# Layer 0's second modulation pass: the third chunk stays on TensorE, the fourth moves to VectorE

A Trainium2 kernel in raw Bass, reviewed for correctness before it was run.

## The reference

~~~python
import jax, jax.numpy as jnp
from jax import lax
import numpy as np
D_MODEL = 1024
BATCH = 1
SEQ = 128
DEPTH = 2
DEC_BATCH = 1
DEC_SEQ = 512
PAST_LEN = 128
GRID_W = 64
HEAD_DIM = 64
N_HEADS = 8
N_KV_HEADS = 2
ATTN_WIDTH = N_HEADS * HEAD_DIM
KV_WIDTH = N_KV_HEADS * HEAD_DIM
POOL_WIDTH = D_MODEL - ATTN_WIDTH
POOL_WINDOWS = (2, 4, 8, 16)
N_POOL_GROUPS = 4
POOL_GROUP_DIM = POOL_WIDTH // N_POOL_GROUPS
IN_WIDTH = ATTN_WIDTH + 2 * KV_WIDTH + POOL_WIDTH
D_FF = 2816
CONV_WIDTH = 3
Q_BLOCK = 128
ROPE_THETA = 10000.0
EPS = 1e-6
N_MOD = 6
kernel_name = 'hybrid_attn_pool_diffusion_trunk'
def rms_norm(x, g):
    xf = x.astype(jnp.float32)
    y = xf * lax.rsqrt(jnp.mean(xf * xf, axis=-1, keepdims=True) + EPS)
    return (y * g.astype(jnp.float32)).astype(x.dtype)
def modulation(cond, w_mod, b_mod):
    m = jax.nn.silu(cond) @ w_mod + b_mod
    return jnp.split(m[:, None, :], N_MOD, axis=-1)
def axial_rope_tables(n_tokens):
    t = jnp.arange(n_tokens)
    row = (t // GRID_W).astype(jnp.float32)
    col = (t % GRID_W).astype(jnp.float32)
    n_freq = HEAD_DIM // 4
    inv = ROPE_THETA ** (-jnp.arange(n_freq, dtype=jnp.float32) / n_freq)
    ang = jnp.concatenate([row[:, None] * inv, col[:, None] * inv], axis=-1)
    return jnp.cos(ang), jnp.sin(ang)
def apply_axial_rope(x, cos, sin):
    b, l, h, d = x.shape
    xf = x.astype(jnp.float32).reshape(b, l, h, 2, 2, d // 4)
    x1, x2 = xf[..., 0, :], xf[..., 1, :]
    c = cos.reshape(l, 1, 2, d // 4)
    s = sin.reshape(l, 1, 2, d // 4)
    out = jnp.stack([x1 * c - x2 * s, x1 * s + x2 * c], axis=-2)
    return out.reshape(b, l, h, d).astype(x.dtype)
def block_attention(q, k, v):
    b, l, h, d = q.shape
    n_blk = l // Q_BLOCK
    grp = h // N_KV_HEADS
    qb = q.reshape(b, n_blk, Q_BLOCK, N_KV_HEADS, grp, d).transpose(1, 0, 2, 3, 4, 5)
    kf = k.astype(jnp.float32)
    vf = v.astype(jnp.float32)
    scale = d ** -0.5
    def one_block(qi):
        s = jnp.einsum('bqkgd,bskd->bkgqs', qi.astype(jnp.float32), kf) * scale
        p = jax.nn.softmax(s, axis=-1)
        return jnp.einsum('bkgqs,bskd->bqkgd', p, vf).astype(q.dtype)
    ob = lax.map(one_block, qb)
    return ob.transpose(1, 0, 2, 3, 4, 5).reshape(b, l, h * d)
def pool_mixer(u, w_pool, pool_scale):
    b, l, _ = u.shape
    ug = u.astype(jnp.float32).reshape(b, l, N_POOL_GROUPS, POOL_GROUP_DIM)
    csum = jnp.pad(jnp.cumsum(ug, axis=1), ((0, 0), (1, 0), (0, 0), (0, 0)))
    t = jnp.arange(l)
    outs = []
    for gi, w in enumerate(POOL_WINDOWS):
        lo = jnp.clip(t - w // 2, 0, l)
        hi = jnp.clip(t + (w - w // 2), 0, l)
        total = csum[:, hi, gi] - csum[:, lo, gi]
        cnt = (hi - lo).astype(jnp.float32)[None, :, None]
        outs.append(total / cnt - ug[:, :, gi])
    pooled = jnp.stack(outs, axis=2)
    mixed = jnp.einsum('blgc,gcd->blgd', pooled, w_pool.astype(jnp.float32))
    return (mixed.reshape(b, l, POOL_WIDTH) * pool_scale).astype(u.dtype)
def conv_ffn(h, w_up, conv_w, conv_b, w_down):
    z = h @ w_up
    zp = jnp.pad(z, ((0, 0), (1, 1), (0, 0)))
    z = zp[:, :-2] * conv_w[0] + zp[:, 1:-1] * conv_w[1] + zp[:, 2:] * conv_w[2] + conv_b
    a, g = jnp.split(z, 2, axis=-1)
    return (jax.nn.silu(a) * g) @ w_down
def mixer_projections(h, w_in, q_norm_g, k_norm_g):
    b, l, _ = h.shape
    proj = h @ w_in
    q, k, v, u = jnp.split(proj, [ATTN_WIDTH, ATTN_WIDTH + KV_WIDTH, ATTN_WIDTH + 2 * KV_WIDTH], axis=-1)
    q = rms_norm(q.reshape(b, l, N_HEADS, HEAD_DIM), q_norm_g)
    k = rms_norm(k.reshape(b, l, N_KV_HEADS, HEAD_DIM), k_norm_g)
    v = v.reshape(b, l, N_KV_HEADS, HEAD_DIM)
    return q, k, v, u
def trunk_layer(x, cond, ctx_k, ctx_v, p):
    sh1, sc1, gt1, sh2, sc2, gt2 = modulation(cond, p['w_mod'], p['b_mod'])
    h = rms_norm(x, p['norm1_g']) * (1.0 + sc1) + sh1
    q, k, v, u = mixer_projections(h, p['w_in'], p['q_norm_g'], p['k_norm_g'])
    if ctx_k is None:
        attn = block_attention(q, k, v)
        new_k, new_v = k, v
    else:
        cos, sin = axial_rope_tables(x.shape[1])
        q = apply_axial_rope(q, cos, sin)
        k = apply_axial_rope(k, cos, sin)
        keys = jnp.concatenate([ctx_k.astype(k.dtype), k], axis=1)
        vals = jnp.concatenate([ctx_v.astype(v.dtype), v], axis=1)
        attn = block_attention(q, keys, vals)
        new_k, new_v = None, None
    pooled = pool_mixer(u, p['w_pool'], p['pool_scale'])
    mix = jnp.concatenate([attn, pooled.astype(attn.dtype)], axis=-1) @ p['w_out']
    x = x + gt1 * mix
    h2 = rms_norm(x, p['norm2_g']) * (1.0 + sc2) + sh2
    x = x + gt2 * conv_ffn(h2, p['w_up'], p['conv_w'], p['conv_b'], p['w_down'])
    return x, new_k, new_v
def setup_inputs(seed: int = 0) -> dict:
    key = jax.random.key(seed)
    ks = jax.random.split(key, 24)
    nrm = jax.random.normal
    f32 = jnp.float32
    d = D_MODEL
    return {
        'x_prompt': nrm(ks[0], (BATCH, SEQ, d), f32),
        'x_sample': nrm(ks[1], (DEC_BATCH, DEC_SEQ, d), f32),
        'cache_k': nrm(ks[2], (DEC_BATCH, DEPTH, PAST_LEN, N_KV_HEADS, HEAD_DIM), f32),
        'cache_v': nrm(ks[3], (DEC_BATCH, DEPTH, PAST_LEN, N_KV_HEADS, HEAD_DIM), f32),
        'c': nrm(ks[4], (DEC_BATCH, d), f32),
        'c_ctx': nrm(ks[5], (d,), f32),
        'w_mod': nrm(ks[6], (DEPTH, d, N_MOD * d), f32) * (0.5 * d ** -0.5),
        'b_mod': nrm(ks[7], (DEPTH, N_MOD * d), f32) * 0.01,
        'norm1_g': 1.0 + 0.05 * nrm(ks[8], (DEPTH, d), f32),
        'w_in': nrm(ks[9], (DEPTH, d, IN_WIDTH), f32) * d ** -0.5,
        'q_norm_g': 1.0 + 0.05 * nrm(ks[10], (DEPTH, HEAD_DIM), f32),
        'k_norm_g': 1.0 + 0.05 * nrm(ks[11], (DEPTH, HEAD_DIM), f32),
        'w_pool': nrm(ks[12], (DEPTH, N_POOL_GROUPS, POOL_GROUP_DIM, POOL_GROUP_DIM), f32) * POOL_GROUP_DIM ** -0.5,
        'pool_scale': 1.0 + 0.05 * nrm(ks[13], (DEPTH, POOL_WIDTH), f32),
        'w_out': nrm(ks[14], (DEPTH, d, d), f32) * d ** -0.5,
        'norm2_g': 1.0 + 0.05 * nrm(ks[15], (DEPTH, d), f32),
        'w_up': nrm(ks[16], (DEPTH, d, 2 * D_FF), f32) * d ** -0.5,
        'conv_w': nrm(ks[17], (DEPTH, CONV_WIDTH, 2 * D_FF), f32) * CONV_WIDTH ** -0.5,
        'conv_b': nrm(ks[18], (DEPTH, 2 * D_FF), f32) * 0.01,
        'w_down': nrm(ks[19], (DEPTH, D_FF, d), f32) * D_FF ** -0.5,
        'final_norm_g': 1.0 + 0.05 * nrm(ks[20], (d,), f32),
    }
def reference(x_prompt, x_sample, cache_k, cache_v, c, c_ctx, w_mod, b_mod, norm1_g, w_in,
              q_norm_g, k_norm_g, w_pool, pool_scale, w_out, norm2_g, w_up, conv_w, conv_b,
              w_down, final_norm_g):
    cond_ctx = c_ctx[None, :]
    xp = x_prompt
    xs = x_sample
    ks_out = []
    vs_out = []
    for i in range(DEPTH):
        p = {'w_mod': w_mod[i], 'b_mod': b_mod[i], 'norm1_g': norm1_g[i], 'w_in': w_in[i],
             'q_norm_g': q_norm_g[i], 'k_norm_g': k_norm_g[i], 'w_pool': w_pool[i],
             'pool_scale': pool_scale[i], 'w_out': w_out[i], 'norm2_g': norm2_g[i],
             'w_up': w_up[i], 'conv_w': conv_w[i], 'conv_b': conv_b[i], 'w_down': w_down[i]}
        xp, k_i, v_i = trunk_layer(xp, cond_ctx, None, None, p)
        ks_out.append(k_i)
        vs_out.append(v_i)
        xs, _, _ = trunk_layer(xs, c, cache_k[:, i], cache_v[:, i], p)
    y_prompt = rms_norm(xp, final_norm_g)
    y_sample = rms_norm(xs, final_norm_g)
    new_cache_k = jnp.stack(ks_out, axis=1)
    new_cache_v = jnp.stack(vs_out, axis=1)
    return (y_prompt, y_sample, new_cache_k, new_cache_v)
_drawn_inputs = setup_inputs
def setup_inputs(seed=0):
    import zlib
    import numpy as np
    out = dict(_drawn_inputs(seed))
    spreads = {}
    factors = {'cache_k': 8.0,
     'cache_v': 6.665,
     'b_mod': 3.696,
     'q_norm_g': 8.0,
     'pool_scale': 3.926,
     'conv_b': 8.0}
    for name, (base, spread) in spreads.items():
        noise = np.random.default_rng([zlib.crc32(name.encode()), seed]).standard_normal(out[name].shape)
        drawn = base * np.exp(spread * noise) if base else spread * noise
        out[name] = __import__('jax').numpy.asarray(drawn.astype(out[name].dtype))
    for name, factor in factors.items():
        out[name] = (out[name] * factor).astype(out[name].dtype)
    return out
~~~

## The kernel before

This version passed the check below.

Parts that the change does not touch are left out, as marked.

~~~python
from contextlib import ExitStack
import numpy as np
import concourse.bass as bass
from concourse import mybir
F32 = mybir.dt.float32
F32R = mybir.dt.float32r
ALU = mybir.AluOpType
ACT = mybir.ActivationFunctionType
AX_X = mybir.AxisListType.X
P = 128
HALF = P // 2
QUAD = 32
EPS = 1e-6
GRID_W = 64
ROPE_THETA = 10000.0
WINDOWS = (2, 4, 8, 16)
PAD = max(WINDOWS) // 2
def ds(start, size):
    return bass.ds(start, size)
def shape_constants(n_prompt, n_sample, head_dim):
    ident = np.eye(P, dtype=np.float32)
    block = np.kron(np.eye(P // head_dim), np.ones((head_dim, head_dim))).astype(np.float32)
# ... lines 23 to 37 left out
    fold = np.tile(np.eye(QUAD), (P // QUAD, P // QUAD))
# ... lines 39 to 41 left out
def build(nc, x_prompt, x_sample, cache_k, cache_v, c, c_ctx, w_mod, b_mod, norm1_g, w_in,
          q_norm_g, k_norm_g, w_pool, pool_scale, w_out, norm2_g, w_up, conv_w, conv_b,
          w_down, final_norm_g, consts, y_prompt, y_sample, new_k, new_v):
    DEPTH, D, IN_WIDTH = w_in.shape
    TP, TS = x_prompt.shape[1], x_sample.shape[1]
    T = TP + TS
    PAST = cache_k.shape[2]
    HD = cache_k.shape[4]
    KV = cache_k.shape[3] * HD
    NPOOL = w_pool.shape[1]
    AW = D - NPOOL * P
    NH = AW // HD
    GRP = NH // cache_k.shape[3]
    FF = w_down.shape[1]
    NK = D // P
    NT = T // P
    NQ = AW // P
    NF = FF // P
    NG = 2
    FG = NF // NG
    N_MOD = 6
    SCALE = float(HD) ** -0.5
    assert TP == P and TS % P == 0 and KV == P and PAST == P and NF % NG == 0
    SEG = ((0, 0, TP), (1, TP, T))
    EDGE = 3 * P
    HALVES = ((0, EDGE), (EDGE, T))
    A_LO, A_HI = EDGE, T
    A_TILES, B_TILES = range(EDGE // P, NT), range(EDGE // P)
    SEG_A, SEG_B = ((1, EDGE, T),), ((0, 0, TP), (1, TP, EDGE))
    N_IN, N_OUT = IN_WIDTH // P, NK
    PER_GROUP = 2 * FG + NK
    PER_LAYER = N_IN + N_OUT + NG * PER_GROUP
    IN_U, IN_K, IN_V, IN_Q = 0, NPOOL, NPOOL + 1, NPOOL + 2
    IN_COLUMN = [AW + 2 * KV + P * g for g in range(NPOOL)] + [AW, AW + KV] + [P * t for t in range(NQ)]
    NE = 1 + NQ
    E_TILE = [IN_K] + [IN_Q + t for t in range(NQ)]
# ... lines 78 to 85 left out
    OWN = [tile_in(L) + 2 for L in range(DEPTH)] + [tile_up(L, 0) + t for L in range(DEPTH) for t in range(3)]
    UNITS = []
# ... lines 88 to 90 left out
    NU = len(UNITS)
    GROUPS = []
# ... lines 93 to 95 left out
    NO = len(GROUPS)
    GROUP_END = {end: i for i, (end, _, _) in enumerate(GROUPS)}
    with ExitStack() as ctx:
        def sb(name, shape, dt=F32, at=ctx):
            return at.enter_context(nc.sbuf_tensor(name, shape, dt))
        def sem(name):
            return ctx.enter_context(nc.semaphore(name))
# ... lines 103 to 126 left out
        v_feat = sb("v_feat", [P, T])
        prob = [sq[:, 0, :], sq[:, 1, :], v_feat[:, :]]
        small = sb("small", [P, 3, 4])
        rtok = sb("rtok", [P, NT])
        rq = sb("rq", [P, 2, NQ * NT * 2])
        cond_cols = ssum[:, 0:NK * QUAD].rearrange("p (k r) -> p k r", k=NK)
        first_rows = mod_acc[:, 1, :].rearrange("p (s c) -> p s c", s=2)
        first_gain = sb("first_gain", [P, NK])
        first_sum = sb("first_sum", [P, 2, 4, 2])
        second_place = [t[:, :, :].rearrange("p s d -> p (s d)") for t in (mod_raw, mod_acc)]
        second_rows = mod_acc[:, 0, 0:512]
        Y_SCALAR, Y_VECTOR = [4, 1], [3, 0, 2]
        XE_SCALAR, XE_VECTOR = [4, 6], [0, 1, 2, 3, 5, 7]
        with ExitStack() as inputs:
            in_hi = sb("in_hi", [P, NK, T], F32R, at=inputs)
            in_lo = sb("in_lo", [P, NK, T], F32R, at=inputs)
            with ExitStack() as own:
                xin = sb("xin", [P, NT, D], at=own)
                rows = sb("rows", [P, DEPTH, 3, P], at=own)
                cond_rows = sb("cond_rows", [2 * NK, P], at=own)
                N_FIRST = 3
                w_first = sb("w_first", [P, N_FIRST, 2, NK, 2 * P], at=own)
                xhat = xin[:, :, :].rearrange("p b d -> p (b d)").rearrange("p (k t) -> p k t", k=NK)
            with ExitStack() as own:
                norm_t = sb("norm_t", [P, 2, T], at=own)
            with ExitStack() as own:
                qk = sb("qk", [P, 3, T], at=own)
                k_rstd = sb("k_rstd", [P, T], at=own)
                keys = sb("keys", [P, T + PAST], at=own)
                q_st = sb("q_st", [P, NH, T], F32R, at=own)
                k_hi = sb("k_hi", [P, KV // HD, T + PAST], F32R, at=own)
                k_lo = sb("k_lo", [P, KV // HD, T + PAST], F32R, at=own)
                rope = sb("rope", [P, 2, TS], at=own)
                prob_t = sb("prob_t", [P, 2, T], at=own)
                w_third_in = [t[:, :, :].rearrange("p g t -> p (g t)")[:, 0:NK * P].rearrange("p (k n) -> p k n", k=NK)
                              for t in (k_hi, k_lo)]
                U_P, U_S = PAD, TP + 2 * PAD
                U_W = U_S + TS + PAD
                u = sb("u", [P, NPOOL, U_W], at=own)
                tree = sb("tree", [P, 2, U_W], at=own)
# ... lines 167 to 177 left out
        pair = [ctx.enter_context(nc.psum_tensor(f"pair{i}", [P, 2 * 512], F32)) for i in range(4)]
        LIN0 = 512 - EDGE
        lin = [pair[i][:, LIN0:LIN0 + T] for i in range(4)]
        MODP = 832
        V_BMOD, V_CONVB, V_N1, V_N2, V_PS, V_QG, V_KG = (0, 0), (0, 48), (0, 92), (0, 100), (0, 108), (0, 112), (0, 113)
        V_TAP = ((1, 0), (1, NF * 2), (2, 0))
        V_FIN = (2, 44)
        N_ROWS = (114, 88, 52)
# ... lines 186 to 198 left out
        s_whi, s_wlo = sem("w_hi_ready"), sem("w_lo_ready")
        s_lin, s_free = sem("lin_done"), sem("lin_free")
        s_gain, s_mfirst = sem("gain_ready"), sem("first_used")
        s_xsq = sem("x_squares_summed")
        s_mraw = [sem(f"mod_loaded{i}") for i in range(2)]
        s_macc, s_mred, s_mod = sem("mod_accumulated"), sem("mod_reduced"), sem("mod_ready")
        s_mpart = sem("mod_part_summed")
        s_sld, s_second = [sem(f"second_loaded{i}") for i in range(2)], sem("second_used")
        s_srow, s_st = sem("second_rows_copied"), sem("second_transposed")
        s_xupd, s_sq, s_ss, s_ss0 = sem("x_updated"), sem("squares_ready"), sem("squares_summed"), sem("sum_cleared")
        s_stat, s_sd, s_rstd, s_bc = sem("stat_done"), sem("std_ready"), sem("rstd_ready"), sem("rstd_spread")
        s_nt, s_hhi, s_h = sem("normed"), sem("h_hi_ready"), sem("h_ready")
        s_lina, s_xa, s_sqa, s_ssa = sem("lin_a_done"), sem("x_a_updated"), sem("squares_a_ready"), sem("squares_a_summed")
        s_ya, s_yta, s_y7, s_yt7 = sem("y_a_gained"), sem("y_a_transposed"), sem("y_b_gained"), sem("y_b_transposed")
        s_ye7 = sem("y_b_copied")
        s_stata, s_sda, s_rstda, s_bca = sem("stat_a_done"), sem("std_a_ready"), sem("rstd_a_ready"), sem("rstd_a_spread")
        s_nta, s_hhia, s_ha = sem("normed_a"), sem("h_a_hi_ready"), sem("h_a_ready")
        s_qsq, s_qst, s_qsd, s_qrs = sem("qk_squared"), sem("qk_stat"), sem("qk_std"), sem("qk_rstd_ready")
        s_nrq, s_kn, s_shuf = sem("rq_negated"), sem("key_normed"), sem("qk_shuffled")
# ... lines 218 to 227 left out
        Q_POOL, Q_OWN = NQ - 1, [e for e in range(1, NQ + 1) if e != NQ - 1]
        NS = len(Q_OWN)
# ... lines 230 to 285 left out
        def _(sp):
            def load_w(n, s, src, nk):
                if not isinstance(n, int) or n >= 2:
                    sp.wait_ge(s_wlo, n - 1)
                sp.dma_start(w_raw[:, s, 0:nk, :], src).then_inc(s_raw[s], 16)
            def load_mod(C, k, s):
                if C is None:
                    return
                if not isinstance(k, int) or unit(C, k) >= 2:
                    sp.wait_ge(s_macc, 2 * k + (2 * unit(C, 0) - 2))
                L, ch = C // N_MOD, C % N_MOD
                sp.dma_start(mod_raw[:, s, :], w_mod[L, ds(k * P, P), ch * D:(ch + 1) * D]).then_inc(s_mraw[s], 16)
            def load_first(f):
                if f >= N_FIRST:
                    sp.wait_ge(s_mfirst, f - N_FIRST + 1)
                for h in range(2):
                    for ch in range(2):
                        src = w_mod[0][h * D // 2:(h + 1) * D // 2, ch * D + f * 2 * P:ch * D + (f + 1) * 2 * P]
                        sp.dma_start(w_first[:, f % N_FIRST, ch, h * NK // 2:(h + 1) * NK // 2, :],
                                     src.rearrange("(i p) n -> p i n", p=P)).then_inc(s_first[2 * f + h], 16)
            def load_second(k):
                if k == 0:
                    sp.wait_ge(s_xsq, NT)
                elif k == 1:
                    sp.wait_ge(s_fcol, NK // 2)
                else:
                    sp.wait_ge(s_second, k - 1)
                sp.dma_start(second_place[k % 2], w_mod[0, k * P:(k + 1) * P, 2 * D:4 * D]).then_inc(s_sld[k % 2], 16)
            def load_in(L, n):
                load_w(tile_in(L) + n, n % 2, w_in_v[L][:, :, IN_COLUMN[n]:IN_COLUMN[n] + P], NK)
            def load_out(L, m):
                load_w(tile_out(L) + m, m % 2, w_out_v[L][:, :, m * P:(m + 1) * P], NK)
            for i, src in enumerate((c_ctx, c.rearrange("a d -> (a d)"))):
                sp.dma_start(cond_rows[i * NK:(i + 1) * NK, :], src.rearrange("(r c) -> r c", c=P)).then_inc(s_crow, 16)
            sp.dma_start(ident, consts[:, 0:P]).then_inc(s_const0, 16)
            sp.dma_start(fold, consts[:, n_const - P:n_const]).then_inc(s_const0, 16)
            for b in range(NT):
                src = x_prompt[0] if b == 0 else x_sample[0, (b - 1) * P:b * P, :]
                sp.dma_start(xin[:, b, :], src).then_inc(s_x[b], 16)
            load_first(0)
            for n in range(2):
# ... lines 327 to 329 left out
            for n in range(2, 4):
                load_in(0, n)
            sp.dma_start(cst[:, P:n_const - P], consts[:, P:n_const - P]).then_inc(s_const, 16)
            load_second(0)
            load_second(1)
            for L in range(DEPTH):
                if L > 0:
                    sp.wait_ge(s_o, L * NU)
                sp.dma_start(past[:, 0, :], cache_k[0, L].rearrange("t h d -> t (h d)")).then_inc(s_past, 16)
                sp.dma_start(past[:, 1, :], cache_v[0, L].rearrange("t h d -> t (h d)")).then_inc(s_past, 16)
                sp.dma_start(wp[:, :, :], w_pool[L].rearrange("g c d -> c g d")).then_inc(s_wp, 16)
                for n in range(N_IN):
                    if L == 0 and 2 <= n < NK:
                        load_second(n)
                    if n + 4 < N_IN:
                        load_in(L, n + 4)
                    else:
                        load_out(L, n + 4 - N_IN)
                if L == 0:
                    sp.wait_ge(s_second, NK)
                    for s in range(2):
                        load_mod(4, s, s)
                def load_up(j, L=L, g=0):
                    for s in range(2):
                        load_w(tile_up(L, g) + 2 * j + s, s,
                               w_up_v[L][:, :, ds(s * FF + (g * FG + j) * P, P)], NK)
                def load_down(i, L, g):
                    for s in range(2):
                        load_w(tile_down(L, g) + 2 * i + s, s,
                               w_down_v[L][:, g * FG:(g + 1) * FG, ds((2 * i + s) * P, P)], FG)
# ... lines 360 to 368 left out
                for g in range(NG):
                    A, B, C = mlp_chunks(L, g)
# ... lines 371 to 401 left out
            for i, b in enumerate(Y_VECTOR):
                sp.wait_ge(s_yn, i + 1)
                dst = y_prompt[0] if b == 0 else y_sample[0, (b - 1) * P:b * P, :]
                sp.dma_start(dst, yout[:, b, :]).then_inc(s_out, 16)
            sp.wait_ge(s_out, 16 * (NT + 2 * DEPTH))
        @block.gpsimd
        def _(pool):
# ... lines 409 to 416 left out
            def add_squares(i, m):
# ... lines 418 to 421 left out
                pool.wait_ge(s_sq, (i - 1) * NK + m + 1)
                pool.tensor_tensor(ssum[:, :], ssum[:, :], sq_slot(m), ALU.add).then_inc(s_ss, 1)
            def sq_slot(m):
                return sq[:, m % 2, :]
            def add_halves(i):
                pool.wait_ge(s_ss, adds(i - 1) + NK - 2)
                pool.wait_ge(s_sqa, 2 * i - 1)
                pool.tensor_tensor(ssum[:, A_LO:A_HI], ssum[:, A_LO:A_HI], sq[:, 0, A_LO:A_HI], ALU.add).then_inc(s_ssa, 1)
                for m in range(NK - 2, NK if i % 2 == 1 else NK - 1):
                    pool.wait_ge(s_ss, adds(i - 1) + m)
# ... lines 432 to 434 left out
            for L in range(DEPTH):
# ... lines 436 to 468 left out
                for e in range(NE):
                    E = L * NE + e
# ... lines 471 to 478 left out
                    if e == Q_POOL:
                        pool.wait_ge(s_qk, E + 1)
                        for i in range(2):
                            a, o = i * HALF, (1 - i) * HALF
                            H = 2 * L + i
# ... lines 484 to 511 left out
        def _(act_e):
# ... lines 513 to 550 left out
            def norm(i, L, which, n, upd, early, after):
# ... lines 552 to 579 left out
                if early:
                    act_e.wait_ge(s_raw[1], 16 * slot_loads(n + 5, 1))
                    act_e.wait_ge(s_lin, n + 2)
                    act_e.activation(w_hi[:, 1, 0:NK, :], w_raw[:, 1, 0:NK, :], ACT.Copy).then_inc(s_whi, 1)
            for src, at, n, t in ((b_mod, 0, 48, 0), (conv_b, 48, 44, 0), (norm1_g, 92, NK, 0), (norm2_g, 100, NK, 0),
                                  (pool_scale, 108, NPOOL, 0)):
# ... lines 586 to 588 left out
            act_e.activation(cond_cols[:, :, 0:2], pair[2][0:P, 0:2 * NK].rearrange("p (c k) -> p k c", c=2),
                             ACT.Silu).then_inc(s_c32, 1)
            act_e.activation(cond[:, :, :].rearrange("p a b -> p (a b)"), pair[2][0:P, 0:2 * NK], ACT.Silu).then_inc(s_cond, 1)
            for src, at in ((q_norm_g, 112), (k_norm_g, 113)):
                for i in range(2):
# ... lines 594 to 609 left out
            for k in XE_SCALAR:
                act_e.wait_ge(s_xt, k + 1)
                act_e.activation(x[:, k, :], pair[k % 2][:, 0:T], ACT.Copy).then_inc(s_xe, 1)
            hi(0, 0, NK)
            for k in range(NK):
                if k == 0 or k % 2 == 1 and k + 1 < NK:
                    f = (k + 1) // 2
                    act_e.wait_ge(s_mfirst, f + 1)
                    if f >= 2:
                        act_e.wait_ge(s_fcol, f - 1)
                    act_e.activation(first_rows[:, f % 2, :], pair[2][:, f % 2 * 512:(f % 2 + 1) * 512], ACT.Copy).then_inc(s_frow, 1)
                if k == 0:
                    for L in range(DEPTH):
# ... lines 623 to 631 left out
                for ci, a, b in SEG:
                    act_e.activation(sq[:, k % 2, a:b], xhat[:, k, a:b], ACT.Identity,
                                     scale=gain[:, 0, 0, ci, k:k + 1],
                                     bias=mod[:, 0, 0, ci, k:k + 1]).then_inc(s_nt, 1)
                act_e.wait_ge(s_nt, 2 * (k + 1))
                act_e.activation(in_hi[:, k, :], sq[:, k % 2, :], ACT.Copy).then_inc(s_hhi, 2)
            for L in range(DEPTH):
                if L == 0:
# ... lines 640 to 647 left out
                def q_hi(e, heads=(0, 1)):
                    act_e.wait_ge(s_qk, L * NE + e + 1)
                    for i in heads:
                        a = i * HALF
                        act_e.activation(q_st[a:a + HALF, 2 * (e - 1) + i, :], qk[a:a + HALF, e % 3, :],
                                         ACT.Copy).then_inc(s_qs_hi, 1)
                for n in range(N_IN):
                    N = tile_in(L) + n
                    if L == 0 and n == NK + 1:
                        act_e.wait_ge(s_second, NK)
                        act_e.activation(second_rows, pair[3][:, 512:1024], ACT.Copy).then_inc(s_srow, 1)
                    act_e.wait_ge(s_lin, N + 1)
                    e = e_of(n)
                    if e is not None:
                        E = L * NE + e
                        if e >= 2:
                            act_e.wait_ge(s_qst, E - 1)
                        elif L > 0:
                            act_e.wait_ge(s_stat, 2 * L)
                        act_e.activation(sq[:, E % 2, :], lin[n % 2], ACT.Square).then_inc(s_qsq, 1)
# ... lines 668 to 671 left out
                        if e == 0:
                            act_e.activation(qk[:, 0, :], lin[n % 2], ACT.Copy).then_inc(s_free, 1)
                        else:
                            act_e.activation(qk[:, e % 3, :], lin[n % 2], ACT.Copy, scale=v(L, V_QG, 0)).then_inc(s_free, 1)
                    elif n == IN_V:
                        act_e.activation(v_feat[:, :], lin[n % 2], ACT.Copy).then_inc(s_free, 1)
                    if N + 2 not in OWN:
                        hi(N + 2, n % 2, NK)
                    if n == IN_K + 1:
                        k_std()
                    if n == IN_Q + 1:
                        act_e.wait_ge(s_vt, L + 1)
                        if L > 0:
                            act_e.wait_ge(s_out, 16 * 2 * L)
                            act_e.wait_ge(s_o, L * NU)
                        act_e.activation(val[:, :, :], pair[2][:, 0:T].rearrange("p (t c) -> p t c", t=NT),
                                         ACT.Copy).then_inc(s_val, 1)
                        act_e.activation(keys[:, TP:TP + PAST], pair[2][:, T:T + P], ACT.Copy).then_inc(s_pk, 1)
                        act_e.wait_ge(s_val, L + 1)
                        act_e.dma_start(new_v[0, L].rearrange("t h d -> t (h d)"), val[:, 0, :]).then_inc(s_out, 16)
                        act_e.wait_ge(s_qk, L * NE + 1)
                        act_e.wait_ge(s_pk, L + 1)
                        for g in range(KV // HD):
                            for a in (g * HALF, (1 - g) * HALF):
                                act_e.activation(k_hi[a:a + HALF, g, :], keys[g * HALF:(g + 1) * HALF, :],
                                                 ACT.Copy).then_inc(s_ks_hi, 1)
                    if n == IN_Q + 2:
                        act_e.wait_ge(s_kt, L + 1)
                        act_e.activation(k_out[:, :], pair[2][:, T:T + P], ACT.Copy).then_inc(s_kout, 1)
                        act_e.wait_ge(s_kout, L + 1)
                        act_e.dma_start(new_k[0, L].rearrange("t h d -> t (h d)"), k_out[:, :]).then_inc(s_out, 16)
                    if IN_Q < n < N_IN - 1:
# ... lines 704 to 712 left out
                for i in range(NU + 4):
# ... lines 714 to 724 left out
                    if 2 <= i < NU + 2:
# ... lines 726 to 728 left out
                        if j >= 4:
                            act_e.wait_ge(s_o, L * NU + j - 3)
                        act_e.activation(prob_place[j % 4][:, 0:nkeys], turned_place(j)[:, 0:nkeys], ACT.Copy).then_inc(s_pte, 1)
                    if i - 4 in GROUP_END:
                        src, dst = o_place(GROUP_END[i - 4])
                        act_e.wait_ge(s_o, L * NU + i - 3)
                        act_e.activation(in_hi[dst], src, ACT.Copy).then_inc(s_ohi, 1)
                up = tile_up(L, 0)
                out = tile_out(L)
                act_e.preload_act_table(ACT.Sqrt)
                for m in range(N_OUT - 2):
                    N = out + m
                    act_e.wait_ge(s_lin, N + 1)
                    hi(N + 2, m % 2, NK)
                    squares(2 * L + 1, upd_out(L) + m + 1, m)
                norm(2 * L + 1, L, 1, out + N_OUT - 2, upd_out(L), True, (0, 4))
                act_e.preload_act_table(ACT.Silu)
                for g in range(NG):
                    def up_iter(j, nxt, nk, L=L, g=g):
                        n = (L * NG + g) * FG + j
                        base = tile_up(L, g)
                        for s in range(2):
                            act_e.wait_ge(s_lin, 2 * j + (base + s + 1))
                            if L + g > 0 or not isinstance(j, int) or j > 0:
                                if s == 0:
# ... lines 754 to 776 left out
                    for m in range(NK - 2 if g == NG - 1 else NK):
                        N = down + m
                        act_e.wait_ge(s_lin, N + 1)
                        if N + 2 < DEPTH * PER_LAYER:
                            hi(N + 2, m % 2, FG if m + 2 < NK else NK)
# ... lines 782 to 791 left out
            def gained(m, a, b, upto, sem_):
                act_e.wait_ge(s_yt, upto)
                act_e.activation(yf[:, m % 2, a:b], x[:, m, a:b], ACT.Copy, scale=v(0, V_FIN, m)).then_inc(sem_, 1)
            def scaled(b):
                act_e.activation(yout[:, b, 0:n_copied(b) * P], yout[:, b, 0:n_copied(b) * P], ACT.Copy, scale=rtok[:, b:b + 1])
# ... lines 797 to 818 left out
        def _(dve):
# ... lines 820 to 840 left out
            def mod_unit_at(C, k, s, half, first, conds=(0, 1)):
# ... lines 842 to 846 left out
                for ci in conds:
                    if first:
                        dve.tensor_scalar(mod_acc[:, ci, :], mod_raw[:, s, :], cond[:, ci, 0:1], None,
                                          ALU.mult).then_inc(s_macc, 1)
                    else:
                        dve.wait_ge(s_macc, 2 * k + (2 * unit(C, 0) + ci - 1))
                        dve.scalar_tensor_tensor(out=mod_acc[:, ci, :], in0=mod_raw[:, s, :],
                                                 scalar=cond[:, ci, ds(k, 1)], in1=mod_acc[:, ci, :],
                                                 op0=ALU.mult, op1=ALU.add).then_inc(s_macc, 1)
            def mod_part_sums(C):
                if C is None:
                    return
                dve.wait_ge(s_macc, 2 * unit(C, NK))
                if C > 4:
                    dve.wait_ge(s_mred, C - 4)
                dve.tensor_reduce(mod_part[:, :, :].rearrange("p i b -> p (i b)"),
                                  mod_acc[:, :, :].rearrange("p i (b r) -> p (i b) r", r=QUAD), AX_X, ALU.add,
                                  apply_transpose=True).then_inc(s_mpart, 1)
            def mod_finish(C):
                if C is None:
                    return
                L, ch = C // N_MOD, C % N_MOD
                if C < 4:
                    dve.wait_ge(s_st, 1)
                    bank = pair[3][:, 512:1024]
                    for ci in range(2):
                        at = 2 * (C % 2)
                        sums = bank.rearrange("p (t j r) -> p j t r", t=4, j=4)[:, at:at + 2, :, ci]
                        ins = dve.tensor_tensor(mod[:, L, ch, ci, :].rearrange("p (j t) -> p j t", j=2), sums,
                                                v(L, V_BMOD, ch * NK, NK).rearrange("p (j t) -> p j t", j=2), ALU.add)
                else:
                    dve.wait_ge(s_mred, C - 3)
                    for r in range(P // QUAD):
                        rows_ = slice(r * QUAD, (r + 1) * QUAD)
                        sums = pair[2][rows_, MODP:MODP + 2 * D // QUAD].rearrange("p (i k r) -> p i k r", i=2, r=P // QUAD)
                        bias = vec[rows_, L, V_BMOD[0], V_BMOD[1] + ch * NK:V_BMOD[1] + (ch + 1) * NK]
                        ins = dve.tensor_tensor(mod[rows_, L, ch, :, :], sums[:, :, :, r],
                                                bias.rearrange("p (o k) -> p o k", o=1).to_broadcast([QUAD, 2, NK]), ALU.add)
                ins.then_inc(s_mod, 1)
                if ch % 3 == 1:
                    dve.wait_ge(s_mod, C + 1)
                    for ci in range(2):
                        ins = dve.scalar_tensor_tensor(out=gain[:, L, ch // 3, ci, :], in0=mod[:, L, ch, ci, :],
                                                       scalar=1.0, in1=v(L, (V_N1, V_N2)[ch // 3], 0, NK),
                                                       op0=ALU.add, op1=ALU.mult)
                    ins.then_inc(s_gain, 1)
            def norm(i, L, which, n, res, C, early, after):
                def scaled(k, half):
                    for ci, a, b in SEG_A if half == 0 else SEG_B:
# ... lines 896 to 900 left out
                        dve.scalar_tensor_tensor(out=norm_t[:, k % 2, a:b], in0=x[:, k, a:b],
                                                 scalar=gain[:, L, which, ci, k:k + 1], in1=lin[3][:, a:b],
                                                 op0=ALU.mult, op1=ALU.mult).then_inc(s_nta if half == 0 else s_nt, 1)
                def low(k, half):
                    for ci, a, b in SEG_A if half == 0 else SEG_B:
# ... lines 906 to 909 left out
                        dve.scalar_tensor_tensor(out=in_lo[:, k, a:b], in0=norm_t[:, k % 2, a:b],
                                                 scalar=mod[:, L, 3 * which, ci, k:k + 1],
                                                 in1=in_hi[:, k, a:b].bitcast(F32),
                                                 op0=ALU.add, op1=ALU.subtract).then_inc(s_ha if half == 0 else s_h, 1)
                if early:
                    lo(n + 2, 0, NK)
# ... lines 916 to 949 left out
            def recip_b(i):
                dve.wait_ge(s_sd, i + 1)
                dve.reciprocal(rtok[:, 0:A_TILES[0]], rtok[:, 0:A_TILES[0]]).then_inc(s_rstd, 1)
            def residual_a(i, s, L, ch, m):
                dve.wait_ge(s_lina, 2 * (i - 1) + s + 1)
                for ci, a, b in SEG_A:
# ... lines 956 to 1014 left out
            for L in range(DEPTH):
# ... lines 1016 to 1025 left out
                def q_recip():
                    dve.wait_ge(s_qsd, 2 * L + 2)
                    dve.reciprocal(rq[:, 0, :], rq[:, 0, :]).then_inc(s_qrs, 1)
                    dve.wait_ge(s_qrs, 2 * L + 2)
                    dve.tensor_scalar(rq[:, 1, :], rq[:, 0, :], -1.0, None, ALU.mult).then_inc(s_nrq, 1)
                def shuffle(e):
                    E = L * NE + e
# ... lines 1033 to 1057 left out
                for n in range(N_IN):
                    N = tile_in(L) + n
                    dve.wait_ge(s_lin, N + 1)
                    if n < NPOOL:
                        if n == 0:
# ... lines 1063 to 1075 left out
                    if n == IN_Q + 1:
                        for g in range(KV // HD):
                            for i, a in enumerate((g * HALF, (1 - g) * HALF)):
                                dve.wait_ge(s_ks_hi, (L * 2 + g) * 2 + 1)
                                own = slice(g * HALF, (g + 1) * HALF)
                                dve.tensor_tensor(k_lo[a:a + HALF, g, :], keys[own, :], k_hi[own, g, :].bitcast(F32),
                                                  ALU.subtract).then_inc(s_ks, 1)
                    if IN_Q < n < N_IN - 1:
                        q_low(n - IN_Q)
                    if L == 0 and n == N_IN - 1:
                        mod_finish(2)
                        mod_finish(3)
                for g in range(NPOOL):
                    pool_low(g)
                    if g == 1:
                        q_recip()
                for i in range(NU + 1):
                    if i < NU:
                        un = L * NU + i
                        nkeys = P if UNITS[i][0] == 0 else T
                        dve.wait_ge(s_s, un + 1)
                        dve.tensor_reduce(small[:, i % 3, 3:4], lin[i % 2][:, 0:nkeys], AX_X, ALU.max).then_inc(s_max, 1)
                        dve.wait_ge(s_max, un + 1)
                        if i >= 3:
# ... lines 1100 to 1104 left out
                    if i > 0:
# ... lines 1106 to 1110 left out
                        dve.tensor_scalar(prob[j][:, 0:nkeys], prob[j][:, 0:nkeys],
                                          small[:, j, 2:3], None, ALU.mult).then_inc(s_prob, 1)
                    if i == 3:
                        dve.wait_ge(s_early, L + 1)
# ... lines 1115 to 1127 left out
                for m in range(N_OUT - 2):
                    N = tile_out(L) + m
# ... lines 1130 to 1140 left out
                for g in range(NG):
                    base = tile_up(L, g)
                    A, B, C = mlp_chunks(L, g)
                    def up_iter(j, nxt, nk, chunk=None, j0=0, L=L, g=g, base=base):
                        n = (L * NG + g) * FG + j
                        for s in range(2):
                            dve.wait_ge(s_ctr, 2 * n + s + 1)
                            tap = 4 * (2 * n + s)
                            for r, (t, sh) in enumerate(((0, -1), (2, 1))):
                                for ci, a, b in SEG:
# ... lines 1151 to 1153 left out
                                    ins = dve.scalar_tensor_tensor(
                                        out=conv[:, s, d0:d1], in0=up_result(g, j, s)[:, d0 + sh:d1 + sh],
                                        scalar=v(L, V_TAP[t], s * NF + g * FG + j), in1=conv[:, s, d0:d1],
                                        op0=ALU.mult, op1=ALU.add).then_inc(s_tap, 1)
                            if isinstance(nxt, int):
                                if g > 0 or j > 0:
# ... lines 1160 to 1219 left out
        def _(pe):
# ... lines 1221 to 1264 left out
            HALF_A, HALF_B = HALVES[1:], HALVES[:1]
# ... lines 1266 to 1371 left out
            def mod_reduce(C):
# ... lines 1373 to 1376 left out
                pe.matmul(pair[2][:, MODP:MODP + 2 * D // QUAD], fold, mod_part[:, :, :].rearrange("p i b -> p (i b)"),
                          start=True, stop=True).then_inc(s_mred, 1)
            def keep_busy(n, dst=pair[2][:, 0:P]):
                for _ in range(n):
# ... lines 1381 to 1420 left out
                    ins.then_inc(s_mfirst, 1)
            def first_columns(f):
                pe.wait_ge(s_frow, f + 1)
                for t in range(4):
                    ins = pe.transpose(first_bank(f)[:, t * P:(t + 1) * P], first_rows[:, f % 2, t * P:(t + 1) * P], ident)
                ins.then_inc(s_fcol, 1)
            def mod_second(k):
                pe.wait_ge(s_sld[k % 2], 16 * (k // 2 + 1))
                for j in range(4):
                    ins = pe.matmul(pair[3][j * QUAD:(j + 1) * QUAD, 512:1024], cond_cols[:, k, :],
                                    second_place[k % 2][:, j * 512:(j + 1) * 512], start=k == 0, stop=k == NK - 1)
                ins.then_inc(s_second, 1)
            pe.wait_ge(s_const0, 16 * 2)
            pe.wait_ge(s_crow, 16 * 2)
            pe.transpose(pair[2][:, 0:2 * NK], cond_rows[:, :], ident[0:2 * NK, 0:2 * NK]).then_inc(s_vec_t, 1)
            pe.wait_ge(s_c32, 1)
            pe.wait_ge(s_cond, 1)
            def x_emptied(k):
                if k in XE_SCALAR:
                    pe.wait_ge(s_xe, XE_SCALAR.index(k) + 1)
# ... lines 1441 to 1454 left out
            N_ROW_DMAS = 5 + 4 + 3 + DEPTH
# ... lines 1456 to 1475 left out
            for L in range(DEPTH):
# ... lines 1477 to 1494 left out
                for n in range(3, N_IN):
# ... lines 1496 to 1499 left out
                    linear(tile_in(L) + n, n % 2, NK, in_hi, in_lo)
                    if n > 0 and e_of(n - 1) is not None:
                        q_stat(L * NE + e_of(n - 1))
                    if L == 0 and n <= NK:
                        mod_second(n - 2)
                        if n == NK:
                            mod_second(n - 1)
                    if L == 0 and n == NK + 1:
                        pe.wait_ge(s_srow, 1)
                        for t in range(4):
                            ins = pe.transpose(pair[3][:, 512 + t * P:512 + (t + 1) * P], second_rows[:, t * P:(t + 1) * P], ident)
                        ins.then_inc(s_st, 1)
                    if n == IN_Q:
                        pe.wait_ge(s_qsd, 2 * L + 1)
                        pe.wait_ge(s_free, L * (N_IN - NPOOL) + IN_V - IN_K + 1)
                        pe.wait_ge(s_past, 32 * (L + 1))
                        for b in range(NT):
                            pe.transpose(pair[2][:, b * P:(b + 1) * P], v_feat[:, b * P:(b + 1) * P], ident)
                        pe.transpose(pair[2][:, T:T + P], past[:, 0, :], ident).then_inc(s_vt, 1)
                    if n == IN_Q + 2:
                        pe.wait_ge(s_pk, L + 1)
                        pe.wait_ge(s_kn, L + 1)
                        pe.transpose(pair[2][:, T:T + P], keys[:, 0:P], ident).then_inc(s_kt, 1)
                pe.wait_ge(s_wp, 16 * (L + 1))
                pe.wait_ge(s_val, L + 1)
                spare = pair[3][:, 512:512 + P]
                for g in range(NPOOL):
# ... lines 1527 to 1537 left out
                    pe.matmul(d[:, EDGE:T], wp[:, g, :], u[:, g, U_S + cut:U_S + TS], start=True,
                              stop=True).then_inc(s_pm, 1)
                    if g == 1:
                        q_stat(L * NE + NQ)
# ... lines 1542 to 1639 left out
                for g in range(NG):
                    base = tile_up(L, g)
                    A, B, C = mlp_chunks(L, g)
# ... lines 1643 to 1679 left out
_INS = ['x_prompt', 'x_sample', 'cache_k', 'cache_v', 'c', 'c_ctx', 'w_mod', 'b_mod', 'norm1_g', 'w_in', 'q_norm_g',
        'k_norm_g', 'w_pool', 'pool_scale', 'w_out', 'norm2_g', 'w_up', 'conv_w', 'conv_b', 'w_down', 'final_norm_g']
def kernel(**inputs):
# ... lines 1683 to 1695 left out
    for name, a in arrays.items():
        args.append(nc.dram_tensor(name, a.shape, _mybir.dt.from_np(a.dtype), kind="ExternalInput").ap())
    outs = [(b, s, d), (db, ds_, d), (b, depth, s, kvh, hd), (b, depth, s, kvh, hd)]
    for i, shape in enumerate(outs):
        args.append(nc.dram_tensor(f"out_{i}_dram", shape, _mybir.dt.float32, kind="ExternalOutput").ap())
# ... lines 1701 to 1704 left out
~~~

## The change

The gate and second-shift chunks of layer 0's modulation were both computed by TensorE from 2048-column loads that filled `mod_raw` and `mod_acc`. The change keeps only the gate chunk on TensorE, with 256 columns per quadrant. The shift chunk is accumulated on VectorE while the input projections run. Its weights stream through `shift_raw`, a buffer placed over the not yet used `k_hi`/`k_lo`, and its partial sums are folded by one small matmul into the spare half of the same PSUM bank.

~~~diff
--- before.py
+++ after.py
@@ -132,10 +132,9 @@
         cond_cols = ssum[:, 0:NK * QUAD].rearrange("p (k r) -> p k r", k=NK)
         first_rows = mod_acc[:, 1, :].rearrange("p (s c) -> p s c", s=2)
         first_gain = sb("first_gain", [P, NK])
         first_sum = sb("first_sum", [P, 2, 4, 2])
-        second_place = [t[:, :, :].rearrange("p s d -> p (s d)") for t in (mod_raw, mod_acc)]
-        second_rows = mod_acc[:, 0, 0:512]
+        second_rows = mod_raw[:, 0, 0:256]
         Y_SCALAR, Y_VECTOR = [4, 1], [3, 0, 2]
         XE_SCALAR, XE_VECTOR = [4, 6], [0, 1, 2, 3, 5, 7]
         with ExitStack() as inputs:
             in_hi = sb("in_hi", [P, NK, T], F32R, at=inputs)
@@ -153,8 +152,10 @@
                 qk = sb("qk", [P, 3, T], at=own)
                 k_rstd = sb("k_rstd", [P, T], at=own)
                 keys = sb("keys", [P, T + PAST], at=own)
                 q_st = sb("q_st", [P, NH, T], F32R, at=own)
+                with ExitStack() as shift:
+                    shift_raw = sb("shift_raw", [P, 2, D], at=shift)
                 k_hi = sb("k_hi", [P, KV // HD, T + PAST], F32R, at=own)
                 k_lo = sb("k_lo", [P, KV // HD, T + PAST], F32R, at=own)
                 rope = sb("rope", [P, 2, TS], at=own)
                 prob_t = sb("prob_t", [P, 2, T], at=own)
@@ -204,8 +205,9 @@
         s_macc, s_mred, s_mod = sem("mod_accumulated"), sem("mod_reduced"), sem("mod_ready")
         s_mpart = sem("mod_part_summed")
         s_sld, s_second = [sem(f"second_loaded{i}") for i in range(2)], sem("second_used")
         s_srow, s_st = sem("second_rows_copied"), sem("second_transposed")
+        s_shld, s_shacc, s_shpart = [sem(f"shift_loaded{i}") for i in range(2)], sem("shift_accumulated"), sem("shift_part_summed")
         s_xupd, s_sq, s_ss, s_ss0 = sem("x_updated"), sem("squares_ready"), sem("squares_summed"), sem("sum_cleared")
         s_stat, s_sd, s_rstd, s_bc = sem("stat_done"), sem("std_ready"), sem("rstd_ready"), sem("rstd_spread")
         s_nt, s_hhi, s_h = sem("normed"), sem("h_hi_ready"), sem("h_ready")
         s_lina, s_xa, s_sqa, s_ssa = sem("lin_a_done"), sem("x_a_updated"), sem("squares_a_ready"), sem("squares_a_summed")
@@ -303,15 +305,19 @@
                         src = w_mod[0][h * D // 2:(h + 1) * D // 2, ch * D + f * 2 * P:ch * D + (f + 1) * 2 * P]
                         sp.dma_start(w_first[:, f % N_FIRST, ch, h * NK // 2:(h + 1) * NK // 2, :],
                                      src.rearrange("(i p) n -> p i n", p=P)).then_inc(s_first[2 * f + h], 16)
             def load_second(k):
-                if k == 0:
+                if k < 2:
                     sp.wait_ge(s_xsq, NT)
-                elif k == 1:
-                    sp.wait_ge(s_fcol, NK // 2)
                 else:
                     sp.wait_ge(s_second, k - 1)
-                sp.dma_start(second_place[k % 2], w_mod[0, k * P:(k + 1) * P, 2 * D:4 * D]).then_inc(s_sld[k % 2], 16)
+                sp.dma_start(mod_raw[:, k % 2, :], w_mod[0, k * P:(k + 1) * P, 2 * D:3 * D]).then_inc(s_sld[k % 2], 16)
+            def load_shift(k):
+                if k < 2:
+                    sp.wait_ge(s_lin, 3)
+                else:
+                    sp.wait_ge(s_shacc, 2 * (k - 1))
+                sp.dma_start(shift_raw[:, k % 2, :], w_mod[0, k * P:(k + 1) * P, 3 * D:4 * D]).then_inc(s_shld[k % 2], 16)
             def load_in(L, n):
                 load_w(tile_in(L) + n, n % 2, w_in_v[L][:, :, IN_COLUMN[n]:IN_COLUMN[n] + P], NK)
             def load_out(L, m):
                 load_w(tile_out(L) + m, m % 2, w_out_v[L][:, :, m * P:(m + 1) * P], NK)
@@ -338,16 +344,21 @@
                 sp.dma_start(past[:, 0, :], cache_k[0, L].rearrange("t h d -> t (h d)")).then_inc(s_past, 16)
                 sp.dma_start(past[:, 1, :], cache_v[0, L].rearrange("t h d -> t (h d)")).then_inc(s_past, 16)
                 sp.dma_start(wp[:, :, :], w_pool[L].rearrange("g c d -> c g d")).then_inc(s_wp, 16)
                 for n in range(N_IN):
+                    if L == 0 and n == 2:
+                        for k in range(2):
+                            load_shift(k)
                     if L == 0 and 2 <= n < NK:
                         load_second(n)
+                        load_shift(n)
                     if n + 4 < N_IN:
                         load_in(L, n + 4)
                     else:
                         load_out(L, n + 4 - N_IN)
                 if L == 0:
                     sp.wait_ge(s_second, NK)
+                    sp.wait_ge(s_st, 1)
                     for s in range(2):
                         load_mod(4, s, s)
                 def load_up(j, L=L, g=0):
                     for s in range(2):
@@ -654,9 +665,9 @@
                 for n in range(N_IN):
                     N = tile_in(L) + n
                     if L == 0 and n == NK + 1:
                         act_e.wait_ge(s_second, NK)
-                        act_e.activation(second_rows, pair[3][:, 512:1024], ACT.Copy).then_inc(s_srow, 1)
+                        act_e.activation(second_rows, pair[3][:, 512:768], ACT.Copy).then_inc(s_srow, 1)
                     act_e.wait_ge(s_lin, N + 1)
                     e = e_of(n)
                     if e is not None:
                         E = L * NE + e
@@ -690,8 +701,10 @@
                         act_e.wait_ge(s_val, L + 1)
                         act_e.dma_start(new_v[0, L].rearrange("t h d -> t (h d)"), val[:, 0, :]).then_inc(s_out, 16)
                         act_e.wait_ge(s_qk, L * NE + 1)
                         act_e.wait_ge(s_pk, L + 1)
+                        if L == 0:
+                            act_e.wait_ge(s_shacc, 2 * NK)
                         for g in range(KV // HD):
                             for a in (g * HALF, (1 - g) * HALF):
                                 act_e.activation(k_hi[a:a + HALF, g, :], keys[g * HALF:(g + 1) * HALF, :],
                                                  ACT.Copy).then_inc(s_ks_hi, 1)
@@ -852,34 +865,54 @@
                         dve.wait_ge(s_macc, 2 * k + (2 * unit(C, 0) + ci - 1))
                         dve.scalar_tensor_tensor(out=mod_acc[:, ci, :], in0=mod_raw[:, s, :],
                                                  scalar=cond[:, ci, ds(k, 1)], in1=mod_acc[:, ci, :],
                                                  op0=ALU.mult, op1=ALU.add).then_inc(s_macc, 1)
+            def shift_unit(k):
+                dve.wait_ge(s_shld[k % 2], 16 * (k // 2 + 1))
+                for ci in range(2):
+                    if k == 0:
+                        dve.tensor_scalar(mod_acc[:, ci, :], shift_raw[:, 0, :], cond[:, ci, 0:1], None,
+                                          ALU.mult).then_inc(s_shacc, 1)
+                    else:
+                        dve.wait_ge(s_shacc, 2 * k + ci - 1)
+                        dve.scalar_tensor_tensor(out=mod_acc[:, ci, :], in0=shift_raw[:, k % 2, :], scalar=cond[:, ci, k:k + 1],
+                                                 in1=mod_acc[:, ci, :], op0=ALU.mult, op1=ALU.add).then_inc(s_shacc, 1)
+            def shift_part_sums():
+                dve.wait_ge(s_shacc, 2 * NK)
+                dve.tensor_reduce(mod_part[:, :, :].rearrange("p i b -> p (i b)"),
+                                  mod_acc[:, :, :].rearrange("p i (b r) -> p (i b) r", r=QUAD), AX_X, ALU.add,
+                                  apply_transpose=True).then_inc(s_shpart, 1)
             def mod_part_sums(C):
                 if C is None:
                     return
                 dve.wait_ge(s_macc, 2 * unit(C, NK))
                 if C > 4:
                     dve.wait_ge(s_mred, C - 4)
+                else:
+                    dve.wait_ge(s_st, 1)
                 dve.tensor_reduce(mod_part[:, :, :].rearrange("p i b -> p (i b)"),
                                   mod_acc[:, :, :].rearrange("p i (b r) -> p (i b) r", r=QUAD), AX_X, ALU.add,
                                   apply_transpose=True).then_inc(s_mpart, 1)
             def mod_finish(C):
                 if C is None:
                     return
                 L, ch = C // N_MOD, C % N_MOD
-                if C < 4:
+                if C == 2:
                     dve.wait_ge(s_st, 1)
-                    bank = pair[3][:, 512:1024]
+                    bank = pair[3][:, 512:768]
                     for ci in range(2):
-                        at = 2 * (C % 2)
-                        sums = bank.rearrange("p (t j r) -> p j t r", t=4, j=4)[:, at:at + 2, :, ci]
-                        ins = dve.tensor_tensor(mod[:, L, ch, ci, :].rearrange("p (j t) -> p j t", j=2), sums,
-                                                v(L, V_BMOD, ch * NK, NK).rearrange("p (j t) -> p j t", j=2), ALU.add)
+                        sums = bank.rearrange("p (t j r) -> p j t r", t=2, j=4)[:, :, :, ci]
+                        ins = dve.tensor_tensor(mod[:, L, ch, ci, :].rearrange("p (j t) -> p j t", j=4), sums,
+                                                v(L, V_BMOD, ch * NK, NK).rearrange("p (j t) -> p j t", j=4), ALU.add)
                 else:
-                    dve.wait_ge(s_mred, C - 3)
+                    if C > 3:
+                        dve.wait_ge(s_mred, C - 3)
+                    else:
+                        dve.wait_ge(s_st, 1)
+                    folded = pair[3][:, 768:] if C == 3 else pair[2][:, MODP:]
                     for r in range(P // QUAD):
                         rows_ = slice(r * QUAD, (r + 1) * QUAD)
-                        sums = pair[2][rows_, MODP:MODP + 2 * D // QUAD].rearrange("p (i k r) -> p i k r", i=2, r=P // QUAD)
+                        sums = folded[rows_, 0:2 * D // QUAD].rearrange("p (i k r) -> p i k r", i=2, r=P // QUAD)
                         bias = vec[rows_, L, V_BMOD[0], V_BMOD[1] + ch * NK:V_BMOD[1] + (ch + 1) * NK]
                         ins = dve.tensor_tensor(mod[rows_, L, ch, :, :], sums[:, :, :, r],
                                                 bias.rearrange("p (o k) -> p o k", o=1).to_broadcast([QUAD, 2, NK]), ALU.add)
                 ins.then_inc(s_mod, 1)
@@ -1081,8 +1114,13 @@
                                 dve.tensor_tensor(k_lo[a:a + HALF, g, :], keys[own, :], k_hi[own, g, :].bitcast(F32),
                                                   ALU.subtract).then_inc(s_ks, 1)
                     if IN_Q < n < N_IN - 1:
                         q_low(n - IN_Q)
+                    if L == 0 and 3 <= n < 7:
+                        for k in range(2 * n - 6, 2 * n - 4):
+                            shift_unit(k)
+                        if n == 6:
+                            shift_part_sums()
                     if L == 0 and n == N_IN - 1:
                         mod_finish(2)
                         mod_finish(3)
                 for g in range(NPOOL):
@@ -1426,10 +1464,10 @@
                 ins.then_inc(s_fcol, 1)
             def mod_second(k):
                 pe.wait_ge(s_sld[k % 2], 16 * (k // 2 + 1))
                 for j in range(4):
-                    ins = pe.matmul(pair[3][j * QUAD:(j + 1) * QUAD, 512:1024], cond_cols[:, k, :],
-                                    second_place[k % 2][:, j * 512:(j + 1) * 512], start=k == 0, stop=k == NK - 1)
+                    ins = pe.matmul(pair[3][j * QUAD:(j + 1) * QUAD, 512:768], cond_cols[:, k, :],
+                                    mod_raw[:, k % 2, j * 256:(j + 1) * 256], start=k == 0, stop=k == NK - 1)
                 ins.then_inc(s_second, 1)
             pe.wait_ge(s_const0, 16 * 2)
             pe.wait_ge(s_crow, 16 * 2)
             pe.transpose(pair[2][:, 0:2 * NK], cond_rows[:, :], ident[0:2 * NK, 0:2 * NK]).then_inc(s_vec_t, 1)
@@ -1505,11 +1543,13 @@
                         if n == NK:
                             mod_second(n - 1)
                     if L == 0 and n == NK + 1:
                         pe.wait_ge(s_srow, 1)
-                        for t in range(4):
-                            ins = pe.transpose(pair[3][:, 512 + t * P:512 + (t + 1) * P], second_rows[:, t * P:(t + 1) * P], ident)
-                        ins.then_inc(s_st, 1)
+                        for t in range(2):
+                            pe.transpose(pair[3][:, 512 + t * P:512 + (t + 1) * P], second_rows[:, t * P:(t + 1) * P], ident)
+                        pe.wait_ge(s_shpart, 1)
+                        pe.matmul(pair[3][:, 768:768 + 2 * D // QUAD], fold, mod_part[:, :, :].rearrange("p i b -> p (i b)"),
+                                  start=True, stop=True).then_inc(s_st, 1)
                     if n == IN_Q:
                         pe.wait_ge(s_qsd, 2 * L + 1)
                         pe.wait_ge(s_free, L * (N_IN - NPOOL) + IN_V - IN_K + 1)
                         pe.wait_ge(s_past, 32 * (L + 1))
~~~

## The check

The check is the build for the chip, then a run in the instruction-level simulator with its race detector on. The run must end, and the outputs must be finite and agree with the reference within bounds. The ways it can end:

A. it passes
B. a data race: two accesses to the same memory (SBUF, PSUM or DRAM) that nothing orders, a PSUM bank conflict among them
C. a semaphore race: a wait that different increments can meet, or an increment or clear that is not ordered with a wait and can change what the wait sees
D. deadlock or hang: instructions wait on each other for ever, whether the build finds the cycle, the simulator stops, or the run times out
E. NaN or inf turns up in an output or on the way
F. wrong values: finite, but they differ from the reference by more than the check allows
G. a read of memory that was never written or still holds another tile's data, or an access out of bounds
H. the build refuses the kernel: no space, an operand or instruction that the hardware rules do not allow, or a check of the builder such as low-precision accumulation
I. the chip stops the program with an error

## The review, before the run

Sizes: D=1024, NK=8, T=640, N_IN=10, IN_K=4, IN_V=5, IN_Q=6.

**`shift_raw` over `k_hi`/`k_lo`.** It takes 8192 bytes per partition. `k_hi` and `k_lo` take 6144 each, so it ends inside `k_lo` and `rope` is untouched.
- Earlier users are `w_first` and the third weight tile, `w_third_in`. `sp.wait_ge(s_lin, 3)` puts the first load after linear tile 2. TensorE has by then finished the first modulation, which that tile needed.
- The later user is ScalarE's `k_hi` write, held by `act_e.wait_ge(s_shacc, 2 * NK)`. The `k_lo` writes follow through `s_ks_hi`.
- Slot reuse: load k waits for `s_shacc` 2(k-1), which is both conditions of unit k-2. `s_shld` 16(k//2+1) matches, with one load per semaphore in flight.

**`mod_acc`.** `first_rows` was its last user. VectorE's unit 0 comes after `s_lin` ≥ 4, hence after TensorE's transposes of those rows. The read-modify-write wait `2 * k + ci - 1` is exactly the count left by unit k-1 for the same ci. Chunk 4 starts after `mod_finish(2)` has waited on `s_st`, which lies behind `s_shpart`.

**`mod_raw`.** Both loads wait for `s_xsq`; the old first load already wrote both halves under that wait. `second_rows` is written after `s_second` ≥ 8. `load_mod(4, …)` now also waits for `s_st`, so it cannot overwrite rows still being transposed.

**`mod_part`.** It is written once before `s_shpart` and read by the fold matmul, which increments `s_st`. `mod_part_sums(4)` waits for `s_st`.

**PSUM.** The PSUM page of the Trainium skill says that a starting matmul clears written-bits over its bank and quadrants and leaves the data. The fold at columns 768:832 therefore keeps the transposes at 512:768, and no accumulation is open there. ScalarE's read precedes the transposes through `s_srow`, and VectorE's reads follow `s_st`. The bank is reused later, but both `mod_finish` calls read that bank at the same place in the program before the change.

**Deadlock.** The longest chain is unit 7, in VectorE's trip n=6.
- It needs `load_shift(7)`, which queues behind `load_second(7)`, and so `s_second` ≥ 6.
- That is `mod_second(5)` in TensorE's trip 7, after `linear` 7, whose low weights were made in VectorE's trip 5.
- `load_out(0, 0)` ahead of it needs low tile 8. The omitted conversion must precede the shift code in trip 6, because the tail of the loop is visible.
- ScalarE blocks at n=7 only after issuing the trip 6 square that `q_stat` needs.
- TensorE's n=9 needs `s_shpart`, signalled after trip 6. The queue's `s_st` wait comes after every input load.

No cycle appears.

**Layout.** Partition j·32+ci, column c holds feature 256j+c. After transposing, k = 2j+t, which matches `t=2, j=4` and the output's `j=4`. The shift path reuses the chunk ≥ 4 reduction, fold and per-quadrant indexing with 64 columns. Weight slices 2D:3D and 3D:4D and bias offset `ch * NK` are right.

**Uninitialised reads and numerics.** All four quadrants of 512:768 are written. `cond` reaches VectorE through TensorE's `s_cond` wait and `s_lin`. The arithmetic is fp32, as for the other chunks.

**Least trust.** `load_second(1)` no longer waits for `s_fcol`, so the `past` and `wp` loads behind it can start earlier. If those tensors shared bytes with `w_first`, this would race. Their allocation is not shown. For layer 1 the wait just ahead of them is for `s_o`, and the printed lines do not settle whether they have storage of their own.

Chances: A 82, B 7, C 1, D 4, E 1, F 2, G 1, H 2, I 0.

Forecast: A

## The result

The version passed the check. It also gave the right result on a Trainium2 chip.

## Why

The version passed the check and gave the right result on the chip. No run with a part left out is shown, so every slip below is reasoned from the code and not run.

**`shift_raw` shares bytes with `k_hi` and `k_lo`.** It takes 2·1024·4 = 8192 bytes per partition. `k_hi` takes 2·768·4 = 6144, so `shift_raw` ends inside `k_lo`.
- Entry is held by `sp.wait_ge(s_lin, 3)`. Input tile 2, whose split weights `w_third_in` sit there, has been multiplied by then. Its input depends on all of the first modulation, so `w_first` is finished too.
- Exit is held by `act_e.wait_ge(s_shacc, 2 * NK)`. The count 16 is the last of 8 units with two increments each.
- Without that second wait, ScalarE could write `k_hi` while VectorE still read weights there.

**Slot reuse.** From k = 2 on, load k waits for `s_shacc` at 2(k-1), the count after unit k-2, which last read that slot. Waiting for one less could leave that unit's second condition still reading.

**`mod_raw` changed its role.** The copied rows moved from `mod_acc` to `mod_raw[:, 0, 0:256]`, the bytes that `load_mod(4, 0, 0)` overwrites. Before the change `s_second` was enough there. Now the added `sp.wait_ge(s_st, 1)` holds that load until the transposes have read the rows. Without it the load could have met those reads.

**`mod_part` and `mod_acc`.** The fold matmul reads `mod_part` and increments `s_st`. `mod_part_sums(4)` waits for `s_st` through the new `else` branch. VectorE reaches chunk 4 only after `mod_finish(2)` has waited for `s_st`, which lies behind `s_shpart`, so `mod_acc` is free by then.

**One increment for three results.** `s_st` is raised by the fold matmul alone, after two transposes. The Trainium skill's page "TensorE: Matmul & The Clock Gate" says that matmuls start and complete in program order, so the one increment also covers the transposes. The fold's `start=True` falls in the same bank, but in columns 768:832. The PSUM page says that it clears status bits and not data, and no sum is open there.

**No cycle.** VectorE's trip n=6 converts low weights in omitted lines and then runs `shift_unit(6)` and `shift_unit(7)`. The sync queue issues `load_out(0, 0)` in its own trip 6 and `load_shift(7)` in trip 7. `load_out(0, 0)` loads tile 10 and waits for `s_wlo` at 9, which means low tile 8.
- That conversion is taken to belong to VectorE's trip 6, as ScalarE's printed `hi(N + 2, n % 2, NK)` does in its own loop. It then comes before the shift code, since the rest of the trip is printed, and the wait is met.
- With the shift code above the conversion, VectorE would wait for a load that stands behind a load waiting for VectorE.

**Index order.** Each quadrant j now holds 256 columns, so a transposed block t gives chunk column k = 2j+t. `t=2, j=4` on the bank and `j=4` on `mod` agree. Keeping `j=2` on the output would not match the new four-by-two view in shape, though its eight elements would still be the same ones in the same order.

**Not settled.** The allocation of `past` and `wp`, any waits beyond `s_wp` and `s_val` before that bank of `pair[3]` is rewritten, and the conversion's exact line are left out above. The pass shows that the run ended with agreeing outputs and that the race detector reported nothing there, and not which wait gave the order.

## On a chip

A simulator pass leaves open the behaviour of real PSUM status bits, which the PSUM page of the Trainium skill describes as one per quadrant and column on trn2, and the real timing of the loads. Here the version was also run on a Trainium2 chip and gave the right result, which closes the question for that run only.

## The review in hindsight

The forecast was right. The step that decided it was the deadlock trace of unit 7: it followed `load_shift(7)` back through `load_second(7)`, `mod_second(5)` and `load_out(0, 0)` to the low conversion in VectorE's trip 6. That found no step on this chain waiting for work behind its own waiter.

The other decisive step was noticing that `second_rows` had moved into `mod_raw`, so that the new `s_st` wait before `load_mod(4, …)` was needed, and that it was present.

The place named as least trusted, the earlier start of the `past` and `wp` loads, turned out harmless as far as the check shows. It rests on left-out allocations, and the review said so. The review could have said why one `s_st` increment on the fold also covers the two transposes before it. It used that fact without stating it, but the conclusion does not change.

## What to carry to other kernels

When scratch storage moves to another buffer, list the next writer of the new place and check that its wait now covers the new last reader. When a load stream is interleaved into an in-order queue with others, trace the last load back through every earlier entry of that queue, and check that none of them waits for work placed after the consumer. For a buffer laid over a later tensor, check the entry wait and the exit wait separately, each with its full count.
